# Moving the two weight-sum additions of the seven-product feed-forward pairs from the vector engine to GpSimd

A Trainium2 kernel in raw Bass, reviewed for correctness before it was run.

## The reference

~~~python
import math
import jax, jax.numpy as jnp
from jax import lax
import numpy as np
D_MODEL = 1024
BATCH = 1
SEQ = 512
DEPTH = 2
DEC_BATCH = 8
DEC_SEQ = 8
PAST_LEN = 4096
PAGE_SIZE = 128
N_MIXERS = 2
N_HEADS = 4
DK = D_MODEL // 8
DV = D_MODEL // 4
QK_W = N_HEADS * DK
V_W = N_HEADS * DV
CONV_W = 4
GATE_RANK = 16
GLA_NORMALIZER = 16.0
D_FF = ((8 * D_MODEL // 3 + 255) // 256) * 256
MLSTM_CHUNK = 64
GLA_CHUNK = 32
N_MLSTM = (DEPTH + 1) // 2
N_GLA = DEPTH // 2
EPS = 1e-6
kernel_name = 'hybrid_mlstm_gla_macaron_step'
def rmsnorm(x, w):
    xf = x.astype(jnp.float32)
    y = xf * lax.rsqrt(jnp.mean(xf * xf, axis=-1, keepdims=True) + EPS)
    return (y * w.astype(jnp.float32)).astype(x.dtype)
def swiglu(x, w_gate, w_up, w_down):
    return (jax.nn.silu(x @ w_gate) * (x @ w_up)) @ w_down
def causal_conv(u, buf, w, b):
    T = u.shape[1]
    full = jnp.concatenate([buf.astype(u.dtype), u], axis=1)
    y = sum(full[:, j:j + T] * w[j] for j in range(CONV_W)) + b
    return y, full[:, -(CONV_W - 1):]
def to_chunks(a, L):
    B, T = a.shape[:2]
    return jnp.moveaxis(a.reshape((B, T // L, L) + a.shape[2:]), 1, 0)
def from_chunks(a):
    n, B, L = a.shape[:3]
    return jnp.moveaxis(a, 0, 1).reshape((B, n * L) + a.shape[3:])
def mlstm_scan(q, k, v, ig, lf, C0, n0, m0):
    T = q.shape[1]
    L = math.gcd(T, MLSTM_CHUNK)
    causal = jnp.tril(jnp.ones((L, L), dtype=bool))
    f32 = jnp.float32
    def step(carry, xs):
        C, n, m = carry
        qc, kc, vc, ic, fc = xs
        b = jnp.cumsum(fc, axis=1)
        a = b + m[:, None, :]
        Dm = b[:, :, None, :] - b[:, None, :, :] + ic[:, None, :, :]
        Dm = jnp.where(causal[None, :, :, None], Dm, -jnp.inf)
        mt = jnp.maximum(a, jnp.max(Dm, axis=2))
        w_inter = jnp.exp(a - mt)
        qk = jnp.einsum('bthk,bshk->btsh', qc, kc) * jnp.exp(Dm - mt[:, :, None, :])
        num = jnp.einsum('btsh,bshv->bthv', qk, vc) + w_inter[..., None] * jnp.einsum('bthk,bhkv->bthv', qc, C)
        den = jnp.sum(qk, axis=2) + w_inter * jnp.einsum('bthk,bhk->bth', qc, n)
        h = num / jnp.maximum(jnp.abs(den), jnp.exp(-mt))[..., None]
        bL = b[:, -1]
        g = bL[:, None, :] - b + ic
        m_new = jnp.maximum(bL + m, jnp.max(g, axis=1))
        sc_prev = jnp.exp(bL + m - m_new)
        sc = jnp.exp(g - m_new[:, None, :])
        C_new = sc_prev[..., None, None] * C + jnp.einsum('bsh,bshk,bshv->bhkv', sc, kc, vc)
        n_new = sc_prev[..., None] * n + jnp.einsum('bsh,bshk->bhk', sc, kc)
        return (C_new, n_new, m_new), h
    xs = tuple(to_chunks(a.astype(f32), L) for a in (q, k, v, ig, lf))
    (C, n, m), hs = lax.scan(step, (C0.astype(f32), n0.astype(f32), m0.astype(f32)), xs)
    return from_chunks(hs), C, n, m
def gla_scan(q, k, v, la, S0):
    T = q.shape[1]
    L = math.gcd(T, GLA_CHUNK)
    causal = jnp.tril(jnp.ones((L, L), dtype=bool))
    f32 = jnp.float32
    def step(S, xs):
        qc, kc, vc, lc = xs
        b = jnp.cumsum(lc, axis=1)
        diff = b[:, :, None] - b[:, None, :]
        decay = jnp.exp(jnp.where(causal[None, :, :, None, None], diff, -jnp.inf))
        att = jnp.einsum('bthk,bshk,btshk->btsh', qc, kc, decay)
        o = jnp.einsum('btsh,bshv->bthv', att, vc) + jnp.einsum('bthk,bhkv->bthv', qc * jnp.exp(b), S)
        bL = b[:, -1]
        S_new = jnp.exp(bL)[..., None] * S + jnp.einsum('bshk,bshv->bhkv', kc * jnp.exp(bL[:, None] - b), vc)
        return S_new, o
    xs = tuple(to_chunks(a.astype(f32), L) for a in (q, k, v, la))
    S, os_ = lax.scan(step, S0.astype(f32), xs)
    return from_chunks(os_), S
def mlstm_mixer(x, conv_buf, C, n, m, w_in, conv_w, conv_b, b_i, b_f, hnorm_w, w_out):
    B, T, _ = x.shape
    proj = x @ w_in
    s0 = 2 * QK_W
    qk_pre, v, o, ig, fg = jnp.split(proj, [s0, s0 + V_W, s0 + 2 * V_W, s0 + 2 * V_W + N_HEADS], axis=-1)
    qk, new_buf = causal_conv(qk_pre, conv_buf, conv_w, conv_b)
    q, k = jnp.split(jax.nn.silu(qk), 2, axis=-1)
    q = q.reshape(B, T, N_HEADS, DK)
    k = k.reshape(B, T, N_HEADS, DK) * (DK ** -0.5)
    v = v.reshape(B, T, N_HEADS, DV)
    ig = (ig + b_i).astype(jnp.float32)
    lf = jax.nn.log_sigmoid((fg + b_f).astype(jnp.float32))
    h, C_new, n_new, m_new = mlstm_scan(q, k, v, ig, lf, C, n, m)
    h = rmsnorm(h, hnorm_w.reshape(N_HEADS, DV)).reshape(B, T, V_W)
    y = ((h * jax.nn.sigmoid(o.astype(jnp.float32))).astype(x.dtype)) @ w_out
    return (y.astype(x.dtype), new_buf.astype(conv_buf.dtype), C_new.astype(C.dtype),
            n_new.astype(n.dtype), m_new.astype(m.dtype))
def gla_mixer(x, S, w_in, w_a2, b_a, hnorm_w, w_out):
    B, T, _ = x.shape
    proj = x @ w_in
    q, k, v, g, a_low = jnp.split(proj, [QK_W, 2 * QK_W, 2 * QK_W + V_W, 2 * QK_W + 2 * V_W], axis=-1)
    q = q.reshape(B, T, N_HEADS, DK) * (DK ** -0.5)
    k = k.reshape(B, T, N_HEADS, DK)
    v = v.reshape(B, T, N_HEADS, DV)
    la = jax.nn.log_sigmoid((a_low @ w_a2 + b_a).astype(jnp.float32)) / GLA_NORMALIZER
    la = la.reshape(B, T, N_HEADS, DK)
    o, S_new = gla_scan(q, k, v, la, S)
    o = rmsnorm(o, hnorm_w.reshape(N_HEADS, DV)).reshape(B, T, V_W)
    y = ((o * jax.nn.silu(g.astype(jnp.float32))).astype(x.dtype)) @ w_out
    return y.astype(x.dtype), S_new.astype(S.dtype)
def trunk(x, C_all, n_all, m_all, conv_all, S_all, norm_w, final_norm_w, ffn_w_gate, ffn_w_up, ffn_w_down,
          mlstm_w_in, mlstm_conv_w, mlstm_conv_b, mlstm_b_i, mlstm_b_f, mlstm_hnorm_w, mlstm_w_out,
          gla_w_in, gla_w_a2, gla_b_a, gla_hnorm_w, gla_w_out):
    new_C, new_n, new_m, new_conv, new_S = [], [], [], [], []
    for l in range(DEPTH):
        x = x + 0.5 * swiglu(rmsnorm(x, norm_w[l, 0]), ffn_w_gate[l, 0], ffn_w_up[l, 0], ffn_w_down[l, 0])
        h = rmsnorm(x, norm_w[l, 1])
        j = l // N_MIXERS
        if l % N_MIXERS == 0:
            y, buf, C, n, m = mlstm_mixer(h, conv_all[j], C_all[j], n_all[j], m_all[j], mlstm_w_in[j],
                                          mlstm_conv_w[j], mlstm_conv_b[j], mlstm_b_i[j], mlstm_b_f[j],
                                          mlstm_hnorm_w[j], mlstm_w_out[j])
            new_C.append(C); new_n.append(n); new_m.append(m); new_conv.append(buf)
        else:
            y, S = gla_mixer(h, S_all[j], gla_w_in[j], gla_w_a2[j], gla_b_a[j], gla_hnorm_w[j], gla_w_out[j])
            new_S.append(S)
        x = x + y
        x = x + 0.5 * swiglu(rmsnorm(x, norm_w[l, 2]), ffn_w_gate[l, 1], ffn_w_up[l, 1], ffn_w_down[l, 1])
    out = rmsnorm(x, final_norm_w)
    return (out, jnp.stack(new_C), jnp.stack(new_n), jnp.stack(new_m), jnp.stack(new_conv), jnp.stack(new_S))
def setup_inputs(seed: int = 0) -> dict:
    key = jax.random.key(seed)
    ks = jax.random.split(key, 24)
    nrm = lambda k, shape, s: jax.random.normal(k, shape, jnp.float32) * s
    mlstm_in_w = 2 * QK_W + 2 * V_W + 2 * N_HEADS
    gla_in_w = 2 * QK_W + 2 * V_W + GATE_RANK
    f_bias = jnp.linspace(3.0, 6.0, N_HEADS, dtype=jnp.float32)[None, :] + nrm(ks[15], (N_MLSTM, N_HEADS), 0.01)
    return {
        'x_prompt': nrm(ks[0], (BATCH, SEQ, D_MODEL), 1.0),
        'x_sample': nrm(ks[1], (DEC_BATCH, DEC_SEQ, D_MODEL), 1.0),
        'state_mlstm_C': nrm(ks[2], (N_MLSTM, DEC_BATCH, N_HEADS, DK, DV), 0.5),
        'state_mlstm_n': nrm(ks[3], (N_MLSTM, DEC_BATCH, N_HEADS, DK), 0.5),
        'state_mlstm_m': nrm(ks[4], (N_MLSTM, DEC_BATCH, N_HEADS), 0.5),
        'state_mlstm_conv': nrm(ks[5], (N_MLSTM, DEC_BATCH, CONV_W - 1, 2 * QK_W), 1.0),
        'state_gla_S': nrm(ks[6], (N_GLA, DEC_BATCH, N_HEADS, DK, DV), 0.5),
        'norm_w': 1.0 + nrm(ks[7], (DEPTH, 3, D_MODEL), 0.02),
        'final_norm_w': 1.0 + nrm(ks[8], (D_MODEL,), 0.02),
        'ffn_w_gate': nrm(ks[9], (DEPTH, 2, D_MODEL, D_FF), D_MODEL ** -0.5),
        'ffn_w_up': nrm(ks[10], (DEPTH, 2, D_MODEL, D_FF), D_MODEL ** -0.5),
        'ffn_w_down': nrm(ks[11], (DEPTH, 2, D_FF, D_MODEL), D_FF ** -0.5),
        'mlstm_w_in': nrm(ks[12], (N_MLSTM, D_MODEL, mlstm_in_w), D_MODEL ** -0.5),
        'mlstm_conv_w': nrm(ks[13], (N_MLSTM, CONV_W, 2 * QK_W), CONV_W ** -0.5),
        'mlstm_conv_b': nrm(ks[14], (N_MLSTM, 2 * QK_W), 0.01),
        'mlstm_b_i': nrm(ks[16], (N_MLSTM, N_HEADS), 0.1),
        'mlstm_b_f': f_bias,
        'mlstm_hnorm_w': 1.0 + nrm(ks[17], (N_MLSTM, V_W), 0.02),
        'mlstm_w_out': nrm(ks[18], (N_MLSTM, V_W, D_MODEL), V_W ** -0.5),
        'gla_w_in': nrm(ks[19], (N_GLA, D_MODEL, gla_in_w), D_MODEL ** -0.5),
        'gla_w_a2': nrm(ks[20], (N_GLA, GATE_RANK, QK_W), GATE_RANK ** -0.5),
        'gla_b_a': nrm(ks[21], (N_GLA, QK_W), 0.01),
        'gla_hnorm_w': 1.0 + nrm(ks[22], (N_GLA, V_W), 0.02),
        'gla_w_out': nrm(ks[23], (N_GLA, V_W, D_MODEL), V_W ** -0.5),
    }
def reference(x_prompt, x_sample, state_mlstm_C, state_mlstm_n, state_mlstm_m, state_mlstm_conv, state_gla_S,
              norm_w, final_norm_w, ffn_w_gate, ffn_w_up, ffn_w_down,
              mlstm_w_in, mlstm_conv_w, mlstm_conv_b, mlstm_b_i, mlstm_b_f, mlstm_hnorm_w, mlstm_w_out,
              gla_w_in, gla_w_a2, gla_b_a, gla_hnorm_w, gla_w_out):
    B = x_prompt.shape[0]
    C0 = jnp.zeros((N_MLSTM, B, N_HEADS, DK, DV), state_mlstm_C.dtype)
    n0 = jnp.zeros((N_MLSTM, B, N_HEADS, DK), state_mlstm_n.dtype)
    m0 = jnp.zeros((N_MLSTM, B, N_HEADS), state_mlstm_m.dtype)
    conv0 = jnp.zeros((N_MLSTM, B, CONV_W - 1, 2 * QK_W), state_mlstm_conv.dtype)
    S0 = jnp.zeros((N_GLA, B, N_HEADS, DK, DV), state_gla_S.dtype)
    y_prompt, C_p, n_p, m_p, conv_p, S_p = trunk(
        x_prompt, C0, n0, m0, conv0, S0, norm_w, final_norm_w, ffn_w_gate, ffn_w_up, ffn_w_down,
        mlstm_w_in, mlstm_conv_w, mlstm_conv_b, mlstm_b_i, mlstm_b_f, mlstm_hnorm_w, mlstm_w_out,
        gla_w_in, gla_w_a2, gla_b_a, gla_hnorm_w, gla_w_out)
    y_sample, C_s, n_s, m_s, conv_s, S_s = trunk(
        x_sample, state_mlstm_C, state_mlstm_n, state_mlstm_m, state_mlstm_conv, state_gla_S,
        norm_w, final_norm_w, ffn_w_gate, ffn_w_up, ffn_w_down,
        mlstm_w_in, mlstm_conv_w, mlstm_conv_b, mlstm_b_i, mlstm_b_f, mlstm_hnorm_w, mlstm_w_out,
        gla_w_in, gla_w_a2, gla_b_a, gla_hnorm_w, gla_w_out)
    return (y_prompt, y_sample, C_p, n_p, m_p, conv_p, S_p, C_s, n_s, m_s, conv_s, S_s)
_drawn_inputs = setup_inputs
def setup_inputs(seed=0):
    import zlib
    import numpy as np
    out = dict(_drawn_inputs(seed))
    spreads = {}
    factors = {'final_norm_w': 2.995, 'mlstm_hnorm_w': 3.27, 'gla_b_a': 8.0, 'gla_hnorm_w': 6.328}
    for name, (base, spread) in spreads.items():
        noise = np.random.default_rng([zlib.crc32(name.encode()), seed]).standard_normal(out[name].shape)
        drawn = base * np.exp(spread * noise) if base else spread * noise
        out[name] = __import__('jax').numpy.asarray(drawn.astype(out[name].dtype))
    for name, factor in factors.items():
        out[name] = (out[name] * factor).astype(out[name].dtype)
    return out
~~~

## The kernel before

This version passed the check below.

Parts that the change does not touch are left out, as marked.

~~~python
import concourse.bass as bass
from concourse import mybir
from contextlib import ExitStack
import numpy as np
D_MODEL = 1024
SEQ, DEC_BATCH, DEC_SEQ = 512, 8, 8
N_HEADS, DK, DV = 4, 128, 256
CONV_W = 4
GATE_RANK = 16
GLA_NORMALIZER = 16.0
D_FF = 2816
EPS = 1e-6
P = 128
SAMPLE = DEC_BATCH * DEC_SEQ
TOK = SAMPLE + SEQ
HALF_TOK = TOK // 2
KT_X = D_MODEL // P
GROUPS = ((0, 8), (8, 8), (16, 6))
N_CH = SEQ // P
TT = 1 + N_CH
TILE_AT = [0] + [SAMPLE + P * c for c in range(N_CH)]
CUT = SAMPLE + 2 * P
TAIL = CONV_W - 1
LEVELS = (1, 2, 4, 8, 16, 32, 64)
S_LEVELS = tuple(w for w in LEVELS if 2 * w <= DEC_SEQ)
NEG = -1e30
QK_SCALE = DK ** -0.5
D_MAX = 1e12
N_NORMS = 7
SSQ_LAST = 4 * (N_NORMS - 1)
PLAIN = (5, 1, 1, 1)
# ... lines 32 to 55 left out
PHASES, N_PAIRS = schedule()
# ... lines 57 to 73 left out
C_ID, C_ONE, C_CAUSAL, C_CAUSAL_S = 0, P, 2 * P, 3 * P
C_BATCH = C_CAUSAL_S + SAMPLE
C_RESET = C_BATCH + DEC_BATCH
C_DROP = C_RESET + TOK
C_ALL = C_DROP + SAMPLE
I_AT, F_AT = 0, 32
GATES = F_AT + N_HEADS
G_LOW = KT_X * GATES
G_ALL = G_LOW + (KT_X - 1) * GATE_RANK + P
O_AT = ((1, 3, 5, 7), (0, 2, 4, 7))
V_AT = ((0, 2, 4, 6), (1, 3, 5, 6))
MX_O = ((3, 6, 9, 12), (13, 16, 19, 24))
MX_V = ((1, 4, 7, 10), (14, 17, 20, 22))
N_LEV = len(LEVELS) + 1
LOG_D_MAX = float(np.log(D_MAX))
UNIT = KT_X // 2 * P
GU = 4 * UNIT
RAW_LOW = KT_X * P
RAW_UP = RAW_LOW + TOK
RAW_ALL = RAW_UP + KT_X * P
CONV_S = TAIL + DEC_SEQ
CONV_P = DEC_BATCH * CONV_S
CONV_OUT = CONV_P + SEQ
CONV_ALL = CONV_OUT + TAIL
def program(nc, io):
    f32, f32r = mybir.dt.float32, mybir.dt.float32r
    ALU, ACT = mybir.AluOpType, mybir.ActivationFunctionType
    ctx = ExitStack()
    with ctx:
        def sb(name, shape, dt=f32):
            return ctx.enter_context(nc.sbuf_tensor(name, shape, dt))
        def sem(name):
            return ctx.enter_context(nc.semaphore(name))
# ... lines 107 to 111 left out
        h_hi = inner.enter_context(nc.sbuf_tensor("h_hi", [P, 8, TOK], f32r))
        h_lo = inner.enter_context(nc.sbuf_tensor("h_lo", [P, 8, TOK], f32r))
# ... lines 114 to 116 left out
        th_hi = inner.enter_context(nc.sbuf_tensor("th_hi", [P, 4, 4, HALF_TOK], f32r))
# ... lines 118 to 127 left out
        conv_w = inner.enter_context(nc.sbuf_tensor("conv_w", [P, KT_X, CONV_W + 1], f32))
        conv_in = inner.enter_context(nc.sbuf_tensor("conv_in", [P, KT_X, DEC_BATCH, TAIL], f32))
        conv_out = inner.enter_context(nc.sbuf_tensor("conv_out", [P, KT_X, DEC_BATCH + 1, TAIL], f32))
# ... lines 131 to 146 left out
        conv_buf = inner.enter_context(nc.sbuf_tensor("conv_buf", [P, 4, CONV_ALL], f32))
        inner.close()
        th_lo = inner.enter_context(nc.sbuf_tensor("th_lo", [P, 4, 4, HALF_TOK], f32r))
# ... lines 150 to 157 left out
        ps = ctx.enter_context(nc.psum_tensor("ps", [P, 8, 512], f32))
# ... lines 159 to 212 left out
        W12_AT, W11_AT, S3_AT, S1_AT, W22_AT = 0, UNIT, RAW_UP - UNIT, RAW_UP, RAW_UP + UNIT
        def raw_unit(half, at):
            return raw[:, half, at:at + UNIT]
        def s2(half):
            return T(8 + half)[:, 0:UNIT]
        def s4(half):
            return T(7 - half)[:, 0:UNIT]
        U_W12, U_W11, U_S2, U_S3, U_S1, U_S4, U_W22 = 0, 1, 2, 3, 1, 2, 3
        def weight_at(kind, blk, k):
            if kind == "G":
                return k // 2 + KT_X // 2 * (k % 2 if blk else 1 - k % 2)
            return k
        def sums_at(ph, i, half):
            return 16 * (ph["by_half"][half] + i + 1)
        def step(i, half):
            return (i, 1) if half == 0 else (i + 1, 0)
        FIRST, SECOND = slice(0, HALF_TOK), slice(HALF_TOK, TOK)
        U2_COPY, U4_COPY = T(3)[:, FIRST], T(3)[:, SECOND]
        PIECES = ((0, CUT), (CUT, TOK))
# ... lines 232 to 271 left out
        N_CONST = len(io["small"]) - 1
        CONST_ALL = 16 * N_CONST
        block = ctx.enter_context(nc.Block())
        @block.sync
        def _(sp):
# ... lines 277 to 284 left out
            def load_mix(pair, mixer, first):
                for blk in range(2):
                    s = 2 * (pair % 2) + blk
                    sp.wait_ge(lo_done, 2 * pair + blk - 3)
                    sp.dma_start(raw_slot(s), io["w_mix"][32 * mixer + first + blk, :, :]).then_inc(raw_full[s], 16)
            def load(ph, i, s, first=False):
                n = 2 * ph["base"] + 4 * i + s
                if not first:
                    sp.wait_ge(lo_done, n - 3)
                sp.dma_start(raw_slot(s, ph["k"] * P),
                             block_source(ph, i, s).rearrange("o p n -> p (o n)")).then_inc(raw_full[s], 16)
            def s3_start(ph, i, half):
                if ph["group"] == 0 and ph["ffn"] % 2:
# ... lines 298 to 410 left out
        def _(pe):
# ... lines 412 to 430 left out
            XN = (lambda k: xn_hi[:, k, :], lambda k: xn_lo[:, k, :])
            Y = (lambda k: h_lo[:, k, :], lambda k: h_hi[:, k // 2 + N_HEADS * (k % 2), :])
# ... lines 433 to 453 left out
            def seven_pair(ph, i, half):
                m = 2 * i + half
                pair, w, b = ph["base"] + m, ph["seven"] + m, 4 * half
                even, odd = (lambda buf, k: buf[:, 2 * k, :]), (lambda buf, k: buf[:, 2 * k + 1, :])
                def product(u, bank, right, first):
# ... lines 459 to 468 left out
                def t_tiles(t):
                    return lambda k: (th_hi[:, t, k, :], th_lo[:, t, k, :])
                if ph["group"]:
                    pe.wait_ge(t_lo_done, 8 * (ph["ffn"] + 1))
                else:
                    pe.wait_ge(u_lo_done, 4 * (ph["ffn"] + 1))
                pe.wait_ge(lo_done, 2 * pair + 1)
                product(U_W11, b + 1, x_tiles(even, 0), True).then_inc(product_done, 1)
                pe.wait_ge(unit_lo, 4 * w + 1)
                product(U_S3, b + 3, t_tiles(2), True).then_inc(product_done, 1)
                pe.wait_ge(unit_lo, 4 * w + 2)
                pe.wait_ge(copy_done, 3 * w + 1)
                product(U_S2, b + 1, t_tiles(1), False).then_inc(product_done, 1)
                product(U_W12, b, x_tiles(odd, 0), False).then_inc(product_done, 1)
                pe.wait_ge(unit_lo, 4 * w + 3)
                pe.wait_ge(copy_done, 3 * w + 2)
                product(U_S1, b + 1, t_tiles(0), False).then_inc(product_done, 1)
                pe.wait_ge(lo_done, 2 * pair + 2)
                pe.wait_ge(part_ready, 2 * w + 1)
                product(U_W22, b + 2, t_tiles(3), False).then_inc(product_done, 1)
                pe.wait_ge(unit_lo, 4 * w + 4)
                pe.wait_ge(copy_done, 3 * w + 3)
                return product(U_S4, b + 1, x_tiles(odd, 1), False)
            def token_sums(norm):
                pe.wait_ge(ssq_done, 4 * (norm + 1))
                if norm == 0:
                    pe.wait_ge(const_in, CONST_ALL)
# ... lines 496 to 499 left out
            def feed_sums(norm):
                pe.wait_ge(ssq_done, 4 * (norm + 1))
                if norm == 0:
                    pe.wait_ge(const_in, CONST_ALL)
# ... lines 504 to 506 left out
            def phase(ph):
                consumer = ph["kind"] == "G" and ph["group"] == 0
                def iteration(i, first_norm=False, bank_wait=True, by_bank=(), seven=()):
                    for half in range(2):
                        pair = ph["base"] + 2 * i + half
                        if bank_wait:
                            pe.wait_ge(psum_free, pair - 1)
                        if half in seven:
                            ins = seven_pair(ph, i, half)
                        else:
                            ins = feature_pair(ph, i, half, half in by_bank, first_norm and half == 0)
                        ins.then_inc(pe_done, 1)
                        if first_norm and half == 0:
                            pe.wait_ge(var_ready, ph["norm"] + 1)
                if consumer and ph["skip"] > 1:
                    iteration(0, first_norm=True, bank_wait=ph["base"] > 0, by_bank=(1,))
                    iteration(1)
                    iteration(2, seven=(1,))
                    iteration(3, seven=(0, 1))
                elif consumer:
                    iteration(0, first_norm=True, seven=(1,))
                    with pe.Fori(1, ph["pairs"] // 2) as i:
                        iteration(i, seven=(0, 1))
                elif ph["kind"] == "D":
                    iteration(0, by_bank=(0,))
                    iteration(1)
                else:
                    with pe.Fori(0, ph["pairs"] // 2) as i:
                        iteration(i, seven=(0, 1))
            def pairwise(bank, bank_s, left, right):
                for c in range(N_CH):
# ... lines 538 to 951 left out
            def last_down(ph):
                base, n = ph["base"], ph["k"] * P
                def sums(c):
                    pe.wait_ge(ssq_done, SSQ_LAST + 4 * (c + 1))
                    nc.tensor.matmul(ps[:, 6 + c, 0:HALF_TOK], ones, half_of(T(5), c), start=True, stop=True)\
                        .then_inc(fsum_done, 1)
# ... lines 958 to 998 left out
        def _(act):
# ... lines 1000 to 1004 left out
            def split(ph, i, half, first=False):
# ... lines 1006 to 1008 left out
                for blk in range(2):
                    slot = 2 * half + blk
                    act.wait_ge(raw_full[slot], 8 * (pair - half) + 16)
                    nc.scalar.activation(w_hi[:, slot, :], raw_slot(slot), ACT.Copy).then_inc(hi_done, 1)
            def split_next(j, i, half):
# ... lines 1014 to 1023 left out
            def weights_high(ph, i, half):
                pair = ph["base"] + 2 * i + half
                act.wait_ge(pe_done, pair - 1)
                act.wait_ge(raw_full[2 * half], 8 * (pair - half) + 16)
                nc.scalar.activation(w_hi[:, 2 * half, :], raw_w(half), ACT.Copy).then_inc(hi_done, 1)
            def sums_high(ph, i, half):
                w = ph["seven"] + 2 * i + half
                act.wait_ge(sums_full[half], sums_at(ph, i, half))
                unit_high(half, U_S3, raw_unit(half, S3_AT)).then_inc(unit_hi, 1)
                act.wait_ge(sum_ready, 2 * w + 1)
                unit_high(half, U_S2, s2(half)).then_inc(unit_hi, 1)
            def product_copy(dst, half):
                return nc.scalar.activation(dst, ps[:, 4 * half + 1, FIRST], ACT.Copy).then_inc(copy_done, 1)
            def seven_start(ph, i, half):
                w = ph["seven"] + 2 * i + half
                act.wait_ge(product_done, 6 * w + 1)
                product_copy(ps[:, 4 * half, FIRST], half)
                unit_high(half, U_S1, raw_unit(half, S1_AT)).then_inc(unit_hi, 1)
            def seven_rest(j, ph, i, half, last):
                w = ph["seven"] + 2 * i + half
                act.wait_ge(product_done, 6 * w + 2)
                unit_high(half, U_W22, raw_unit(half, W22_AT)).then_inc(hi_done, 1)
                if not last:
                    weights_high(ph, *step(i, half))
                act.wait_ge(product_done, 6 * w + 3)
                product_copy(U2_COPY, half)
                act.wait_ge(sum_ready, 2 * w + 2)
                unit_high(half, U_S4, s4(half)).then_inc(unit_hi, 1)
                act.wait_ge(product_done, 6 * w + 5)
                product_copy(U4_COPY, half)
# ... lines 1054 to 1057 left out
            def seven_rows(ph, i, half, last):
                m = 2 * i + half
                w, pair, b = ph["seven"] + m, ph["base"] + m, 4 * half
                if ph["group"]:
                    act.wait_ge(pe_done, pair + 1)
                    nc.scalar.activation(cut2(T(0)), ps[:, b:b + 2, FIRST], ACT.Silu).then_inc(gate_done, 1)
# ... lines 1064 to 1081 left out
            def squares(norm, pp):
                if pp >= 2:
                    act.wait_ge(ssq_done, 4 * norm + pp - 1)
                nc.scalar.activation(T2(5) if pp == 0 else T2(3), x[:, 2 * pp:2 * pp + 2, :], ACT.Square)\
                    .then_inc(sq_done, 1)
            def norm_root(n):
                act.wait_ge(var_ready, n + 1)
                nc.scalar.activation(rstd[:, :], T(7), ACT.Sqrt).then_inc(rstd_ready, 1)
            def feed_log(ph):
                act.wait_ge(feed_done, ph["ffn"] + 1)
                nc.scalar.activation(cut2(T(7)), ps[:, 5:8:2, FIRST], ACT.Ln, bias=eps, scale=1.0 / D_MODEL)\
                    .then_inc(var_ready, 1)
            def feed_root(n):
                act.wait_ge(var_ready, n + 1)
                nc.scalar.activation(rstd[:, :], T(7), ACT.Exp, scale=-0.5).then_inc(rstd_ready, 1)
            def evac_g(ph, i, half, between=None):
                m = 2 * i + half
# ... lines 1099 to 1106 left out
            def u_even(ph, pp):
                act.wait_ge(ssq_done, 4 * ph["norm"] + 3)
                if pp >= 2:
                    act.wait_ge(u_sum, 4 * ph["ffn"] + pp - 1)
# ... lines 1111 to 1118 left out
            def feeds(j):
                return j + 1 < len(PHASES) and PHASES[j + 1]["kind"] == "G" and PHASES[j + 1]["skip"] == 1
            def u_high(ph, pp):
                act.wait_ge(u_sum, 4 * ph["ffn"] + pp + 1)
                nc.scalar.activation(th_hi[:, :, pp, :], T2(0).rearrange("p a (c n) -> p (a c) n", c=2), ACT.Copy)\
                    .then_inc(u_hi_done, 1)
            def g_phase(j, ph):
                n = ph["pairs"] // 2
                def seven_half(i, half, last=False):
                    seven_rest(j, ph, i, half, last)
                    seven_rows(ph, i, half, last)
                if ph["group"]:
                    seven_start(ph, 0, 0)
                    with act.Fori(0, n - 1) as i:
                        seven_half(i, 0)
                        seven_half(i, 1)
                elif ph["skip"] == 1:
                    u_high(ph, 3)
                    weights_high(ph, 0, 1)
# ... lines 1138 to 1170 left out
            def d_phase(j, ph):
                for pp in range(4):
# ... lines 1173 to 1175 left out
                    else:
                        split_next(j, pp // 2, pp % 2)
                    if ph["group"] == 0:
                        for n in ((0, 1), (2,), (3,), ())[pp]:
                            t_high(ph, n)
# ... lines 1181 to 1413 left out
            def last_down(j, ph):
                base, n = ph["base"], ph["k"] * P
                def late_split(pp):
                    act.wait_ge(pe_done, base)
                    for blk in range(2):
                        slot = 2 * (pp % 2) + blk
                        act.wait_ge(raw_full[slot], 8 * (base + 2) + 16)
                        nc.scalar.activation(late_weights(xn_hi, pp, blk, n), raw_slot(slot, n), ACT.Copy)\
                            .then_inc(hi_done, 1)
                def half_squares(i):
                    c, pp = i // 4, i % 4
                    act.wait_ge(psum_free, base + i + 1)
                    if pp >= 2:
                        act.wait_ge(ssq_done, SSQ_LAST + 4 * c + pp - 1)
                    nc.scalar.activation(half_of(T2(5) if pp == 0 else T2(3), c), half_of(x[:, 2 * pp:2 * pp + 2, :], c),
                                         ACT.Square).then_inc(sq_done, 1)
                def half_root(c):
                    act.wait_ge(var_ready, N_NORMS + c)
                    nc.scalar.activation(half_of(rstd[:, :], c), half_of(T(7), c), ACT.Sqrt).then_inc(rstd_ready, 1)
                split(ph, 0, 1)
                late_split(2)
# ... lines 1435 to 1437 left out
                    half_squares(i)
                half_root(0)
                for i in range(5, 8):
                    half_squares(i)
                half_root(1)
            act.wait_ge(zero_done, 2)
            nc.scalar.activation(rstd[SAMPLE:P, 0:1], vs_lo[SAMPLE:P, 0:1].bitcast(f32), ACT.Copy)
            act.wait_ge(norm_in, 16)
            for pp in range(4):
                act.wait_ge(x_in[pp], 16)
                xn_high(0, 2 * pp)
                xn_high(0, 2 * pp + 1)
                if pp == 0:
                    split(PHASES[0], 0, 0, first=True)
                else:
                    squares(0, pp - 1)
            squares(0, 3)
            act.wait_ge(const_in, CONST_ALL)
            nc.scalar.activation(gate_hi[:, :], gate_raw, ACT.Copy).then_inc(gate_hi_done, 1)
            act_phases = {"G": g_phase, "D": d_phase, "OUT": mix_out}
            act_mixers = {"QK": (mlstm_qk, gla_qk), "MIX": (mlstm_mix, gla_mix)}
            for j, ph in enumerate(PHASES):
                if ph["base"] + ph["pairs"] == N_PAIRS:
                    last_down(j, ph)
                elif ph["kind"] in act_mixers:
                    act_mixers[ph["kind"]][ph["mixer"]](j, ph)
                else:
                    act_phases[ph["kind"]](j, ph)
        @block.gpsimd
        def _(pool):
            G = nc.gpsimd
            G.memset(eps, EPS).then_inc(zero_done, 1)
            pool.wait_ge(zero_done, 1)
            G.memset(vs_lo[SAMPLE:P, :].bitcast(f32), 0.0).then_inc(zero_done, 1)
            def weight_sums(ffn):
                for ph in PHASES:
                    if ph["kind"] != "G" or ph["ffn"] != ffn:
                        continue
                    for m in range(ph["skip"], ph["pairs"]):
                        i, half, pair = m // 2, m % 2, ph["base"] + m
                        pool.wait_ge(raw_full[2 * half + 1], 8 * (pair - half) + 16)
                        pool.wait_ge(s3_full[half], sums_at(ph, i, half))
                        G.dma_start(raw[:, half, S3_AT:S1_AT + UNIT], io["w_gu"][ffn * (D_FF // P) + ph["k0"] + m, :,
                                                                                2 * UNIT:4 * UNIT],
                                    accum_op=ALU.add).then_inc(sums_full[half], 16)
            weight_sums(0)
            for u in range(2 * N_HEADS):
                if u == N_HEADS:
                    weight_sums(1)
                    weight_sums(2)
                if u % N_HEADS == 0:
                    pool.wait_ge(rstd_ready, 2 if u == 0 else 5)
                    for t in (1, 2) if u == 0 else (2, 3, 4):
                        nc.gpsimd.memset(T(t)[SAMPLE:P, SEQ:TOK], 0.0).then_inc(att_zero, 1)
                hs = slice(u % N_HEADS * DV, (u % N_HEADS + 1) * DV)
                pool.wait_ge(vs_hi_done, 2 * u + 2)
                G.tensor_tensor(vs_lo[0:SAMPLE, :], v_tok[0:SAMPLE, 0, hs], vs_hi[0:SAMPLE, :].bitcast(f32), ALU.subtract)\
                    .then_inc(vs_lo_done, 1)
                pool.wait_ge(ktok_ready, u + 1)
                G.tensor_copy(k_hl[0:SAMPLE, :], k_tok_s[:, :]).then_inc(pool_chain, 1)
                pool.wait_ge(pool_chain, 2 * u + 1)
                G.tensor_tensor(k_hl[SAMPLE:P, :], k_tok_s[:, :], k_hl[0:SAMPLE, :].bitcast(f32), ALU.subtract)\
                    .then_inc(pool_chain, 1)
                pool.wait_ge(pool_chain, 2 * u + 2)
                if u:
                    pool.wait_ge(us_half, 2 * u)
                    pool.wait_ge(keys_b_done, u)
                G.tensor_tensor(k_tok_b[:, :, :], bcast_mid(k_hl[:, :].bitcast(f32), DEC_BATCH), bcast(batch2, DK),
                                ALU.mult).then_inc(keys_b_done, 1)
                pool.wait_ge(hsq_done, u + 1)
                pool.wait_ge(hsq_s_done, u + 1)
                nc.gpsimd.tensor_tensor(T(5), T(5), T(6), ALU.add).then_inc(hsq_sum, 1)
            weight_sums(3)
        @block.vector
        def _(dve):
            V = nc.vector
            chain = [0]
            def own(ins):
                chain[0] += 1
                ins.then_inc(dve_chain, 1)
                dve.wait_ge(dve_chain, chain[0])
            def split(ph, i, half, blocks=range(2)):
                pair = ph["base"] + 2 * i + half
                for blk in blocks:
                    slot = 2 * half + blk
                    dve.wait_ge(hi_done, 2 * pair + blk + 1)
                    V.tensor_tensor(w_lo[:, slot, :], raw_slot(slot), w_hi[:, slot, :].bitcast(f32),
                                    ALU.subtract).then_inc(lo_done, 1)
            def split_next(j, i, half):
                ph = PHASES[j]
                if half == 0:
                    split(ph, i, 1)
                elif isinstance(i, int) and 2 * i + 2 == ph["pairs"]:
                    if j + 1 < len(PHASES):
                        split(PHASES[j + 1], 0, 0)
                else:
                    split(ph, i + 1, 0)
            def unit_low(half, u, src):
                return V.tensor_tensor(unit(w_lo, half, u), src, unit(w_hi, half, u).bitcast(f32), ALU.subtract)
            def sum_2(ph, i, half):
                pair = ph["base"] + 2 * i + half
                dve.wait_ge(raw_full[2 * half], 8 * (pair - half) + 16)
                dve.wait_ge(sums_full[half], sums_at(ph, i, half))
                V.tensor_tensor(s2(half), raw_unit(half, S1_AT), raw_unit(half, W11_AT), ALU.add).then_inc(sum_ready, 1)
            def sum_4(ph, i, half):
                dve.wait_ge(sum_ready, 2 * (ph["seven"] + 2 * i + half) + 1)
                V.tensor_tensor(s4(half), raw_unit(half, W12_AT), s2(half), ALU.add).then_inc(sum_ready, 1)
            def weights_low(ph, i, half):
                dve.wait_ge(hi_done, 2 * (ph["base"] + 2 * i + half) + 1)
                V.tensor_tensor(w_lo[:, 2 * half, :], raw_w(half), w_hi[:, 2 * half, :].bitcast(f32), ALU.subtract)\
                    .then_inc(lo_done, 1)
            def sums_low(ph, i, half):
                w = ph["seven"] + 2 * i + half
                dve.wait_ge(unit_hi, 4 * w + 1)
                unit_low(half, U_S3, raw_unit(half, S3_AT)).then_inc(unit_lo, 1)
                dve.wait_ge(unit_hi, 4 * w + 2)
                unit_low(half, U_S2, s2(half)).then_inc(unit_lo, 1)
            def rows_scale(ph, i, half):
                m, b = 2 * i + half, 4 * half
                dve.wait_ge(pe_done, ph["base"] + m + 1)
                V.tensor_tensor(cut2(T(0)), ps[:, b:b + 2, FIRST], cut2(rstd[:, :]), ALU.mult).then_inc(gate_ready, 1)
                dve.wait_ge(part_ready, 2 * (ph["seven"] + m) + 2)
                V.tensor_tensor(cut2(T(1)), ps[:, b + 2:b + 4, FIRST], cut2(rstd[:, :]), ALU.mult).then_inc(up_ready, 1)
            def rows_product(ph, i, half):
                m, b = 2 * i + half, 4 * half
                w = ph["seven"] + m
                dve.wait_ge(gate_done, w + 1)
                if ph["group"]:
                    dve.wait_ge(part_ready, 2 * w + 2)
                    up = ps[:, b + 2:b + 4, FIRST]
                else:
                    dve.wait_ge(up_ready, ph["scaled"] + m + 1)
                    up = cut2(T(1))
                V.tensor_tensor(cut2(T(2)), cut2(T(0)), up, ALU.mult).then_inc(psum_free, 1)
            def rows_low(ph, i, half):
                m = 2 * i + half
                dve.wait_ge(psum_free, ph["base"] + m + 1)
                dve.wait_ge(hh_done, ph["hidden"] + m + 1)
                hh = h_hi[:, bass.ds(m, 1), :].rearrange("p o t -> p (o t)").bitcast(f32)
                V.tensor_tensor(h_lo[:, bass.ds(m, 1), :].rearrange("p o t -> p (o t)"), T(2), hh, ALU.subtract)\
                    .then_inc(hl_ready, 1)
            def seven_pair(j, ph, i, half, before, last):
                pair, w, b = ph["base"] + 2 * i + half, ph["seven"] + 2 * i + half, 4 * half
                after = step(i, half)
                if before and ph["group"] == 0:
                    rows_scale(ph, *before)
                if before:
                    rows_product(ph, *before)
                dve.wait_ge(unit_hi, 4 * w + 3)
                unit_low(half, U_S1, raw_unit(half, S1_AT)).then_inc(unit_lo, 1)
                if before:
                    rows_low(ph, *before)
                dve.wait_ge(hi_done, 2 * pair + 2)
                unit_low(half, U_W22, raw_unit(half, W22_AT)).then_inc(lo_done, 1)
                dve.wait_ge(copy_done, 3 * w + 2)
                dve.wait_ge(product_done, 6 * w + 2)
                V.tensor_tensor(ps[:, b + 2, FIRST], ps[:, b + 3, FIRST], U2_COPY, ALU.add).then_inc(part_ready, 1)
                dve.wait_ge(unit_hi, 4 * w + 4)
                unit_low(half, U_S4, s4(half)).then_inc(unit_lo, 1)
                if last:
                    split(PHASES[j + 1], 0, 0, (0,))
                else:
                    sum_2(ph, *after)
                    sum_4(ph, *after)
                    weights_low(ph, *after)
                dve.wait_ge(copy_done, 3 * w + 3)
                V.tensor_tensor(ps[:, b + 3, FIRST], ps[:, b + 3, FIRST], U4_COPY, ALU.add).then_inc(part_ready, 1)
                if last:
                    split(PHASES[j + 1], 0, 0, (1,))
                else:
                    sums_low(ph, *after)
            def sums_early(ph, i, half):
                sum_2(ph, i, half)
                sum_4(ph, i, half)
                weights_low(ph, i, half)
                sums_low(ph, i, half)
            def u_sums(ph, pp):
                n = 4 * ph["ffn"] + pp
                even = T(3 + pp % 2) if ph["skip"] > 1 else T(2)
                odd, w_odd = x[:, 2 * pp + 1, :], norm_w[:, ph["norm"], 2 * pp + 1:2 * pp + 2]
                minus = neg_w[:, ph["ffn"], pp:pp + 1]
                dve.wait_ge(even_ready, n + 1)
                own(V.tensor_tensor(T(0)[:, FIRST], even[:, FIRST], even[:, SECOND], ALU.subtract))
                V.scalar_tensor_tensor(T(1)[:, FIRST], odd[:, SECOND], w_odd, even[:, SECOND], ALU.mult, ALU.subtract)
                own(V.scalar_tensor_tensor(T(0)[:, SECOND], odd[:, SECOND], minus, T(0)[:, FIRST], ALU.mult,
                                           ALU.subtract))
                V.scalar_tensor_tensor(T(1)[:, SECOND], odd[:, FIRST], minus, T(0)[:, SECOND], ALU.mult,
                                       ALU.subtract).then_inc(u_sum, 1)
            def u_low(ph, pp):
                n = 4 * ph["ffn"] + pp
                dve.wait_ge(u_sum, n + 1)
                dve.wait_ge(u_hi_done, n + 1)
                if pp == 0 and ph["ffn"] % 2:
                    dve.wait_ge(state_out, 32 * N_HEADS * (ph["ffn"] // 2 + 1))
                V.tensor_tensor(th_lo[:, :, pp, :], T2(0).rearrange("p a (c n) -> p (a c) n", c=2),
                                th_hi[:, :, pp, :].bitcast(f32), ALU.subtract).then_inc(u_lo_done, 1)
                dve.wait_ge(u_lo_done, n + 1)
            def feeds(j):
                return j + 1 < len(PHASES) and PHASES[j + 1]["kind"] == "G" and PHASES[j + 1]["skip"] == 1
            def t_sums(ph, pp):
                n = 8 * ph["ffn"] + 2 * pp
                xs = slice(2 * pp, 2 * pp + 2)
                even, odd = T(3), T(4)
                if pp:
                    dve.wait_ge(t_lo_done, n)
                own(V.tensor_tensor(T2(3), xn_hi[:, xs, :].bitcast(f32), xn_lo[:, xs, :].bitcast(f32), ALU.add))
                V.tensor_tensor(T2(3), T2(3), bcast_mid(rstd[:, :], 2), ALU.mult).then_inc(t_ready, 1)
                dve.wait_ge(t_ready, n + 1)
                own(V.tensor_tensor(T(5)[:, FIRST], even[:, FIRST], even[:, SECOND], ALU.subtract))
                V.tensor_tensor(T(6)[:, FIRST], odd[:, SECOND], even[:, SECOND], ALU.subtract)
                own(V.scalar_tensor_tensor(T(5)[:, SECOND], odd[:, SECOND], -1.0, T(5)[:, FIRST], ALU.mult,
                                           ALU.subtract))
                V.scalar_tensor_tensor(T(6)[:, SECOND], odd[:, FIRST], -1.0, T(5)[:, SECOND], ALU.mult,
                                       ALU.subtract).then_inc(t_ready, 1)
                dve.wait_ge(t_hi_done, n + 1)
                V.tensor_tensor(xn_lo[:, xs, :], T2(3), xn_hi[:, xs, :].bitcast(f32), ALU.subtract)\
                    .then_inc(t_lo_done, 1)
                dve.wait_ge(t_ready, n + 2)
                dve.wait_ge(t_hi_done, n + 2)
# ... lines 1657 to 1662 left out
            def add_squares(norm, pp):
                dve.wait_ge(sq_done, 4 * norm + pp + 1)
                if pp:
                    if pp > 1:
                        dve.wait_ge(ssq_done, 4 * norm + pp - 1)
                    V.tensor_tensor(T2(5), T2(5), T2(3), ALU.add).then_inc(ssq_done, 1)
                if pp == 3:
                    dve.wait_ge(ssq_done, 4 * norm + 3)
                    V.tensor_tensor(T(5), T(5), T(6), ALU.add).then_inc(ssq_done, 1)
            def norm_variance():
                own(V.tensor_scalar(T(7).rearrange("p (j n) -> p j n", j=3), ps[:, 0:3, HALF_TOK:HALF_TOK + 192],
                                    1.0 / D_MODEL, EPS, ALU.mult, ALU.add))
                V.reciprocal(T(7), T(7)).then_inc(var_ready, 1)
            def norm_rstd(n):
                norm_variance()
                dve.wait_ge(rstd_ready, n + 1)
            def evac_g(ph, i, half):
                m = 2 * i + half
# ... lines 1681 to 1694 left out
            def g_phase(j, ph):
                n = ph["pairs"] // 2
                if ph["group"]:
                    seven_pair(j, ph, 0, 0, None, False)
                    seven_pair(j, ph, 0, 1, (0, 0), False)
                    with dve.Fori(1, n - 1) as i:
                        seven_pair(j, ph, i, 0, (i - 1, 1), False)
                        seven_pair(j, ph, i, 1, (i, 0), False)
                elif ph["skip"] == 1:
                    u_low(ph, 3)
                    sums_early(ph, 0, 1)
                    dve.wait_ge(pe_done, ph["base"] + 1)
                    dve.wait_ge(rstd_ready, ph["norm"] + 1)
                    evac_g(ph, 0, 0)
                    seven_pair(j, ph, 0, 1, None, False)
# ... lines 1710 to 1712 left out
                else:
                    for m, sums in enumerate((0, None, 1, 2, 3)):
# ... lines 1715 to 1723 left out
                        if m == 0:
                            dve.wait_ge(rstd_ready, ph["norm"] + 1)
                        evac_g(ph, i, half)
                    seven_pair(j, ph, 2, 1, None, False)
                seven_pair(j, ph, n - 1, 0, (n - 2, 1), False)
                seven_pair(j, ph, n - 1, 1, (n - 1, 0), True)
                if ph["group"] == 0:
                    rows_scale(ph, n - 1, 1)
                rows_product(ph, n - 1, 1)
# ... lines 1733 to 1751 left out
            def d_phase(j, ph):
                for pp in range(4):
                    if pp == 3 and not ph["last"]:
                        after = PHASES[j + 1], 0, 0
                        sums_early(*after)
                    else:
                        split_next(j, pp // 2, pp % 2)
                    if ph["group"] == 0:
                        for n in ((0, 1), (2,), (3,), ())[pp]:
                            t_sums(ph, n)
# ... lines 1762 to 1777 left out
            def row_sums():
                R = slice(0, N_HEADS)
# ... lines 1780 to 1789 left out
            def row_maxima():
                R = slice(0, N_HEADS)
# ... lines 1792 to 1830 left out
            def mlstm_qk(j, ph):
# ... lines 1832 to 1835 left out
                split(ph, 1, 0)
                dve.wait_ge(rstd_ready, ph["norm"] + 1)
                V.memset(conv_buf[:, :, CONV_P:CONV_P + TAIL], 0.0)
                before_conv(0)
# ... lines 1840 to 2196 left out
            def last_down(j, ph):
# ... lines 2198 to 2210 left out
                def half_sum(i):
                    c, pp = i // 4, i % 4
                    dve.wait_ge(sq_done, 4 * (N_NORMS - 1) + i + 1)
                    if pp:
                        if pp > 1:
                            dve.wait_ge(ssq_done, SSQ_LAST + 4 * c + pp - 1)
                        t = half_of(T2(5), c)
                        V.tensor_tensor(t, t, half_of(T2(3), c), ALU.add).then_inc(ssq_done, 1)
                    if pp == 3:
                        dve.wait_ge(ssq_done, SSQ_LAST + 4 * c + 3)
                        t = half_of(T(5), c)
                        V.tensor_tensor(t, t, half_of(T(6), c), ALU.add).then_inc(ssq_done, 1)
                def half_variance(c):
                    t = half_of(T(7), c)
# ... lines 2225 to 2227 left out
                def finals(c):
                    dve.wait_ge(rstd_ready, N_NORMS + c)
                    for m in range(KT_X):
                        xs = half_of(x[:, m, :], c)
# ... lines 2232 to 2273 left out
def kernel(**inputs):
# ... lines 2275 to 2328 left out
    for group in (arrays, small):
        for name, v in group.items():
            v = np.ascontiguousarray(v)
            feed["in_" + name] = v
            ap = nc.dram_tensor("in_" + name, v.shape, mybir.dt.from_np(v.dtype), kind="ExternalInput").ap()
            if group is small:
                io["small"].append(ap)
            else:
                io[name] = ap
    for name, shape in outs.items():
        io[name] = nc.dram_tensor("out_" + name, shape, mybir.dt.float32, kind="ExternalOutput").ap()
    io["rows"] = nc.dram_tensor("rows_all", (3, N_HEADS, TOK), mybir.dt.float32).ap()
# ... lines 2341 to 2351 left out
~~~

## The change

The seven-product pairs need two sums of weight blocks, `s2 = S1 + W11` and `s4 = W12 + s2`, which the vector engine used to compute between its other work. The change computes them on GpSimd in `weight_sums`, directly after the accumulating DMA that forms S3 and S1, so that the busy vector engine loses two additions per pair. `sum_ready` keeps its numbering of two per pair. `weights_low` now waits for the second sum, so the raw slot cannot be reloaded before GpSimd has read it, and GpSimd waits on `unit_lo`, `ssq_done` and `rstd_ready` before it reuses the scratch tiles.

~~~diff
--- before.py
+++ after.py
@@ -1479,8 +1479,22 @@
                         pool.wait_ge(s3_full[half], sums_at(ph, i, half))
                         G.dma_start(raw[:, half, S3_AT:S1_AT + UNIT], io["w_gu"][ffn * (D_FF // P) + ph["k0"] + m, :,
                                                                                 2 * UNIT:4 * UNIT],
                                     accum_op=ALU.add).then_inc(sums_full[half], 16)
+                        w = ph["seven"] + m
+                        pool.wait_ge(raw_full[2 * half], 8 * (pair - half) + 16)
+                        pool.wait_ge(sums_full[half], sums_at(ph, i, half))
+                        if ph["group"] == 0 and m == ph["skip"]:
+                            pool.wait_ge(ssq_done, 4 * (ph["norm"] + 1))
+                        if ph["group"] == 0:
+                            if half == 0:
+                                pool.wait_ge(rstd_ready, ph["norm"] + 1)
+                        G.tensor_tensor(s2(half), raw_unit(half, S1_AT), raw_unit(half, W11_AT), ALU.add)\
+                            .then_inc(sum_ready, 1)
+                        pool.wait_ge(sum_ready, 2 * w + 1)
+                        if w > 1:
+                            pool.wait_ge(unit_lo, 4 * (w - 1))
+                        G.tensor_tensor(s4(half), raw_unit(half, W12_AT), s2(half), ALU.add).then_inc(sum_ready, 1)
             weight_sums(0)
             for u in range(2 * N_HEADS):
                 if u == N_HEADS:
                     weight_sums(1)
@@ -1533,18 +1547,11 @@
                 else:
                     split(ph, i + 1, 0)
             def unit_low(half, u, src):
                 return V.tensor_tensor(unit(w_lo, half, u), src, unit(w_hi, half, u).bitcast(f32), ALU.subtract)
-            def sum_2(ph, i, half):
-                pair = ph["base"] + 2 * i + half
-                dve.wait_ge(raw_full[2 * half], 8 * (pair - half) + 16)
-                dve.wait_ge(sums_full[half], sums_at(ph, i, half))
-                V.tensor_tensor(s2(half), raw_unit(half, S1_AT), raw_unit(half, W11_AT), ALU.add).then_inc(sum_ready, 1)
-            def sum_4(ph, i, half):
-                dve.wait_ge(sum_ready, 2 * (ph["seven"] + 2 * i + half) + 1)
-                V.tensor_tensor(s4(half), raw_unit(half, W12_AT), s2(half), ALU.add).then_inc(sum_ready, 1)
             def weights_low(ph, i, half):
                 dve.wait_ge(hi_done, 2 * (ph["base"] + 2 * i + half) + 1)
+                dve.wait_ge(sum_ready, 2 * (ph["seven"] + 2 * i + half) + 2)
                 V.tensor_tensor(w_lo[:, 2 * half, :], raw_w(half), w_hi[:, 2 * half, :].bitcast(f32), ALU.subtract)\
                     .then_inc(lo_done, 1)
             def sums_low(ph, i, half):
                 w = ph["seven"] + 2 * i + half
@@ -1596,20 +1603,16 @@
                 unit_low(half, U_S4, s4(half)).then_inc(unit_lo, 1)
                 if last:
                     split(PHASES[j + 1], 0, 0, (0,))
                 else:
-                    sum_2(ph, *after)
-                    sum_4(ph, *after)
                     weights_low(ph, *after)
                 dve.wait_ge(copy_done, 3 * w + 3)
                 V.tensor_tensor(ps[:, b + 3, FIRST], ps[:, b + 3, FIRST], U4_COPY, ALU.add).then_inc(part_ready, 1)
                 if last:
                     split(PHASES[j + 1], 0, 0, (1,))
                 else:
                     sums_low(ph, *after)
             def sums_early(ph, i, half):
-                sum_2(ph, i, half)
-                sum_4(ph, i, half)
                 weights_low(ph, i, half)
                 sums_low(ph, i, half)
             def u_sums(ph, pp):
                 n = 4 * ph["ffn"] + pp
~~~

## The check

The check is the build for the chip, then a run in the instruction-level simulator with its race detector on. The run must end, and the outputs must be finite and agree with the reference within bounds. The ways it can end:

A. it passes
B. a data race: two accesses to the same memory (SBUF, PSUM or DRAM) that nothing orders, a PSUM bank conflict among them
C. a semaphore race: a wait that different increments can meet, or an increment or clear that is not ordered with a wait and can change what the wait sees
D. deadlock or hang: instructions wait on each other for ever, whether the build finds the cycle, the simulator stops, or the run times out
E. NaN or inf turns up in an output or on the way
F. wrong values: finite, but they differ from the reference by more than the check allows
G. a read of memory that was never written or still holds another tile's data, or an access out of bounds
H. the build refuses the kernel: no space, an operand or instruction that the hardware rules do not allow, or a check of the builder such as low-precision accumulation
I. the chip stops the program with an error

## The review, before the run

The main risk is scratch reuse. The sums live in shared tiles: `s2(half)` is T(8) or T(9), and `s4(half)` is T(7) for half 0 and T(6) for half 1. The vector engine's own waits ahead of the sums used to separate them from its other uses of these tiles. Now GpSimd's waits must put each sum after the earlier uses.

**Counts on `sum_ready`.** GpSimd makes two increments per seven-pair, in order of w. ACT waits for 2w+1 and 2w+2, and `weights_low` waits for 2w+2. The vector increments are gone, so the totals match.

**Raw slots.** GpSimd waits for `raw_full[2*half+1]`, `raw_full[2*half]` and its own `sums_full[half]` before it reads S1, W11 and W12. The reload of a slot waits for `lo_done`, and `weights_low` now raises that only after sum 2w+2. Safe.

**GpSimd after GpSimd.** `s4` reads `s2` after `pool.wait_ge(sum_ready, 2 * w + 1)`. The Trainium skill's "GPSIMD Engine Reference" says consecutive Pool instructions are no barrier between cores. The wait is present anyway.

**Reuse between seven-pairs.** `s4` waits for `unit_lo >= 4*(w-1)`, which covers all four low parts of w-2. `s2` has no such wait. Within a phase the load of slot 2*half+1 waits for both `lo_done` increments of pair-2, and the W22 low part follows the S2 low part on the vector engine. Safe.

**Group 0.** At m == skip (5 or 1, both half 1), `ssq_done >= 4*(norm+1)` orders the T(6) write after the norm's T(5)+T(6). `rstd_ready` orders the T(7) writes of half 0 after the root has read T(7). `evac_g` works in T(0), T(1) and T(2), so that function does not overwrite these sums. Safe.

**Group 1, m = 1: the least trusted place.** Neither new group-0 wait applies here. GpSimd writes `s4(1)` = T(6). In the preceding D phase of group 0, `t_sums` uses T(5) and T(6) as scratch: `V.tensor_tensor(T(6)[:, FIRST], odd[:, SECOND], even[:, SECOND], ALU.subtract)`, then the second half of T(6), followed by the `t_hi_done` handshake with ACT.

Let B be the base pair of group 1.
- The load of slot 3 for pair B+1 waits for `lo_done >= 2(B+1)+1-3 = 2B`. Slot 2 needs 2B-1.
- The count 2B is reached by the split of the last D pair. In `d_phase` that is `split_next` at pp = 2, which comes before `t_sums(ph, 3)` in the same trip.
- `unit_lo >= 4*(w-1)` with w = seven+1 asks only for the increments of group 0, all made before the D phase.
- `s3_full` and `sums_full` concern raw weights. No visible line ties them to `t_lo_done` or `t_hi_done`.
- The m = 0 step on GpSimd needs still earlier `lo_done` counts.

So GpSimd may write T(6) while `t_sums(3)` and `t_high` still use it. Formerly `sum_4` for m = 1 ran inside `seven_pair(j, ph, 0, 0, ...)`, after the whole D phase. The load, accumulating DMA and `s2` add may delay the write by several microseconds, about as long as `t_sums(3)` takes, but delay is not order. A wait on `t_lo_done >= 8*(ffn+1)` would close this. The pattern recurs in every feed-forward block, first in block 0.

**Deadlock.** Sum w needs the S4 low part of w-2. The vector engine issues that before it waits for sum w in `weights_low`. The norm waits refer to work that each engine does before it needs the sums they hold back. No cycle found.

**Build and numerics.** All operands are fp32 SBUF tiles of 512 columns, with no PSUM on GpSimd. The arithmetic is unchanged.

Part of the SP and D-phase code is not shown; a hidden wait there could still supply the order.

A 13%, B 78%, C 1%, D 3%, E 1%, F 3%, G 0.5%, H 0.4%, I 0.1%

Forecast: B

## The result

The version failed with a data race.

~~~text
RaceCondition: Single-core race (core 0)
WRITE(scratch) without proper synchronization with prior op READ(scratch) which is DVE instruction #146, but this WRITE is only synchronized with DVE instructions through #138.
Prior Instruction I-19065 : DVE TensorTensor wait:S[t_hi_done]>=8 out=[dt.float32r@th_lo_set+864:[[4608, 128], [1152, 4], [1, 288]]] in=[dt.float32@scratch_set+2880:[[5760, 128], [1, 1152]], dt.float32@th_hi_set+864:[[4608, 128], [1152, 4], [1, 288]]] op=AluOpType.subtract  update:S[t_lo_done]++1
Current Instruction I-17961 :  PL TensorTensor wait:S[unit_lo]>=12 out=[dt.float32@scratch_set+3456:[[5760, 128], [1, 512]]] in=[dt.float32@raw_set+2624:[[5248, 128], [1, 512]], dt.float32@scratch_set+5184:[[5760, 128], [1, 512]]] op=AluOpType.add  update:S[sum_ready]++1
~~~

## The repair

A later version passed the same check. Against the failing version:

~~~diff
--- before.py
+++ after.py
@@ -1485,18 +1485,20 @@
                         pool.wait_ge(sums_full[half], sums_at(ph, i, half))
                         if ph["group"] == 0 and m == ph["skip"]:
                             pool.wait_ge(ssq_done, 4 * (ph["norm"] + 1))
                         if ph["group"] == 0:
                             if half == 0:
                                 pool.wait_ge(rstd_ready, ph["norm"] + 1)
                         G.tensor_tensor(s2(half), raw_unit(half, S1_AT), raw_unit(half, W11_AT), ALU.add)\
                             .then_inc(sum_ready, 1)
                         pool.wait_ge(sum_ready, 2 * w + 1)
+                        if ph["group"] == 1:
+                            pool.wait_ge(t_lo_done, 8 * (ffn + 1))
                         if w > 1:
                             pool.wait_ge(unit_lo, 4 * (w - 1))
                         G.tensor_tensor(s4(half), raw_unit(half, W12_AT), s2(half), ALU.add).then_inc(sum_ready, 1)
             weight_sums(0)
             for u in range(2 * N_HEADS):
                 if u == N_HEADS:
                     weight_sums(1)
                     weight_sums(2)
                 if u % N_HEADS == 0:
~~~

## Why

The moved `s4` addition wrote scratch tile T(6) with nothing ordering it after the vector engine's last use of that tile.

**Decoding the message.** A scratch tile has TOK = 576 columns.
- The write at `scratch_set+3456` is at 6 × 576, so it is T(6), 512 columns.
- Its inputs are `raw_set+2624`, which is `raw` half 1 at `W12_AT` (RAW_ALL = 2624), and `scratch_set+5184` = 9 × 576, which is T(9).
- The instruction is therefore `G.tensor_tensor(s4(half), raw_unit(half, W12_AT), s2(half), ALU.add)` with half 1.
- Its wait `unit_lo>=12` equals `4 * (w - 1)`, so w = 4. The first group of block 0 runs three seven-pairs (m = 5, 6, 7, from `PLAIN` and the calls `seven=(1,)` and `seven=(0, 1)`), which are w = 0 to 2. Group 1 starts at w = 3, so w = 4 is its m = 1.

The prior read takes 1152 columns from `scratch_set+2880` = 5 × 576, so it covers T(5) and T(6). It reads `th_hi` at offset 864 = 3 × 288 and waits for `t_hi_done` 8. In `t_sums` the last visible wait is `dve.wait_ge(t_hi_done, n + 2)` with `n = 8 * ph["ffn"] + 2 * pp`, so this is block 0, pp = 3. The instruction forms the low half of the T operands in `th_lo`.

**Why the write could come first.** Pool reached `s4(1)` through these waits.
- The load of slot 3 of pair B+1, with B the base of group 1, waits for `lo_done` n - 3 = 2B. That value is reached by the split of the last D pair, which `d_phase` runs at pp = 2, just before `t_sums(ph, 3)`.
- `unit_lo>=12` asks only for the four low parts of each of the three group 0 seven-pairs, all earlier.
- The waits on `sums_full` and `sum_ready` follow Pool's own work on raw weights. The code that raises `s3_full` is left out; by the report it brought no order after a later vector instruction.

The report says Pool was synchronized only through DVE #138, and the racing read is #146. `t_sums` issues seven visible vector operations plus the reported one, eight in all. That fits #138 being the last split instruction before `t_sums(ph, 3)`.

Before the change, `sum_4` for m = 1 ran on the vector engine inside the seven-pair of m = 0, after the D phase. Its place there behind waits such as the one on `product_done`, which PE raises after its own wait on `t_lo_done`, protected T(6). Moving the addition to Pool removed that order, and no wait replaced it.

**The repair.** `if ph["group"] == 1:` with `pool.wait_ge(t_lo_done, 8 * (ffn + 1))` before the `s4` addition supplies it. `t_sums` raises `t_lo_done` twice per pp, eight times per block, and the eighth is the increment on the racing read itself. That read itself waits for `t_hi_done` 8, so the work that signals this count (by its name ACT's `t_high`, whose body is left out) is covered too. PE already used the same count for the T tiles.

Group 2 needs no wait of its own, because Pool runs it after group 1. No cycle arises: `t_sums(ph, 3)` comes at pp = 2, and the vector engine first waits for a group 1 sum in `sums_early` at pp = 3. This is a real ordering edge, not a way round the checker. The repair holds nothing else, and the repaired version passed.

**Not settled.** The report does not say whether any value was actually overwritten in the simulated run.

## On a chip

Yes, it could do harm. The Trainium skill's "Trainium Architecture — The Big Picture" says that engines run in parallel and that unsynchronized access to one memory is a real hazard; by the code, an early `s4` would give wrong `th_lo` values, and late `t_sums` writes to T(6) would spoil `s4`. Whether the timing of a chip would hit the window was not run.

## The review in hindsight

The review forecast B and placed it on the tile, the pair and the instruction group that the tool named. The deciding step was counting the slot 3 load's wait to `lo_done` 2B and finding that this count is reached "at pp = 2, which comes before `t_sums(ph, 3)` in the same trip", together with the observation that `unit_lo >= 4*(w-1)` asks only for group 0 increments. The closing wait it proposed, `t_lo_done >= 8*(ffn+1)`, is the one the repair adds.

One small gap: for m = 0 it says only that the required `lo_done` counts are still earlier, which makes that step sound exposed as well. It does not add that m = 0 writes T(8) and T(7), while `t_sums` uses T(3) to T(6), so there is no clash with `t_sums` there.

## What to carry to other kernels

When work moves from one engine to another, order every later user of its tiles after it, and list every tile it reads or writes and every earlier user of that tile on any engine, since the waits ahead of it on the old engine were doing silent work. For each, find the wait on the new engine whose count is raised by the last user itself or by something ordered after it. A wait reached through a long chain of loads and sums gives no order later than the increments which that chain itself waits for: compute those counts and find their places in the other engine's code. Check the first trip of each phase separately, because waits aimed at reuse inside a phase may not cover a different user in the phase before.
